# A change to a kernel

A Trainium2 kernel in raw Bass. Each change is traced through the code before it is run; then its result is given, and at the end why.

## The inputs

From the reference program:

~~~python
D_MODEL = 1024
BATCH = 1
SEQ = 512
DEPTH = 2
HEAD_DIM = 64
FOX_HEADS = (3 * D_MODEL) // (8 * HEAD_DIM)
FOX_WIDTH = FOX_HEADS * HEAD_DIM
DIFF_QK_DIM = 32
DIFF_V_DIM = 2 * DIFF_QK_DIM
DIFF_HEADS = D_MODEL // (4 * DIFF_V_DIM)
DIFF_WIDTH = DIFF_HEADS * DIFF_V_DIM
SGU_HEAD_DIM = 64
SGU_WIDTH = D_MODEL - FOX_WIDTH - DIFF_WIDTH
SGU_HEADS = SGU_WIDTH // SGU_HEAD_DIM
CHUNK = 128
Q_BLOCK = 128
IN_COLS = 3 * FOX_WIDTH + FOX_HEADS + 3 * DIFF_WIDTH + 2 * SGU_WIDTH
D_FF = 2816
ALPHA = (2 * DEPTH) ** 0.25
BETA = (8 * DEPTH) ** -0.25
LN_EPS = 1e-5
NEG_INF = -1e30
kernel_name = 'hybrid_fox_diff_sgu_macaron_deepnorm'
_drawn_inputs = setup_inputs
def setup_inputs(seed: int = 0) -> dict:
    key = jax.random.key(seed)
    ks = jax.random.split(key, 32)
    L, D, F = DEPTH, D_MODEL, D_FF
    def nrm(k, shape, scale):
        return jax.random.normal(k, shape, jnp.float32) * scale
    def gain(k, shape):
        return 1.0 + nrm(k, shape, 0.02)
    return {
        'x': nrm(ks[0], (BATCH, SEQ, D), 1.0),
        'ffn_a_w_gate': nrm(ks[1], (L, D, F), D ** -0.5),
        'ffn_a_w_up': nrm(ks[2], (L, D, F), D ** -0.5),
        'ffn_a_w_down': nrm(ks[3], (L, F, D), BETA * F ** -0.5),
        'norm_a_g': gain(ks[4], (L, D)),
        'norm_a_b': nrm(ks[5], (L, D), 0.02),
        'w_in': nrm(ks[6], (L, D, IN_COLS), D ** -0.5),
        'fox_f_bias': jax.random.uniform(ks[7], (L, FOX_HEADS), jnp.float32, 1.0, 4.0),
        'diff_lambda_q1': nrm(ks[8], (L, DIFF_QK_DIM), 0.1),
        'diff_lambda_k1': nrm(ks[9], (L, DIFF_QK_DIM), 0.1),
        'diff_lambda_q2': nrm(ks[10], (L, DIFF_QK_DIM), 0.1),
        'diff_lambda_k2': nrm(ks[11], (L, DIFF_QK_DIM), 0.1),
        'diff_norm_g': gain(ks[12], (L, DIFF_WIDTH)),
        'sgu_norm_g': gain(ks[13], (L, SGU_WIDTH)),
        'sgu_norm_b': nrm(ks[14], (L, SGU_WIDTH), 0.02),
        'sgu_w_s': nrm(ks[15], (L, SGU_HEADS, CHUNK, CHUNK), CHUNK ** -0.5),
        'sgu_b_s': 1.0 + nrm(ks[16], (L, SGU_HEADS, CHUNK), 0.1),
        'w_out': nrm(ks[17], (L, D, D), BETA * D ** -0.5),
        'norm_m_g': gain(ks[18], (L, D)),
        'norm_m_b': nrm(ks[19], (L, D), 0.02),
        'ffn_b_w_gate': nrm(ks[20], (L, D, F), D ** -0.5),
        'ffn_b_w_up': nrm(ks[21], (L, D, F), D ** -0.5),
        'ffn_b_w_down': nrm(ks[22], (L, F, D), BETA * F ** -0.5),
        'norm_b_g': gain(ks[23], (L, D)),
        'norm_b_b': nrm(ks[24], (L, D), 0.02),
    }
def setup_inputs(seed=0):
    import zlib
    import numpy as np
    out = dict(_drawn_inputs(seed))
    spreads = {}
    factors = {'diff_lambda_q1': 2.923,
     'diff_lambda_k1': 7.174,
     'diff_lambda_q2': 3.924,
     'diff_lambda_k2': 3.282,
     'diff_norm_g': 22.378,
     'sgu_norm_g': 32.903,
     'sgu_norm_b': 33.629,
     'sgu_b_s': 2.892}
    for name, (base, spread) in spreads.items():
        noise = np.random.default_rng([zlib.crc32(name.encode()), seed]).standard_normal(out[name].shape)
        drawn = base * np.exp(spread * noise) if base else spread * noise
        out[name] = __import__('jax').numpy.asarray(drawn.astype(out[name].dtype))
    for name, factor in factors.items():
        out[name] = (out[name] * factor).astype(out[name].dtype)
    return out
~~~

## The kernel

This version passes the check below. Parts that the changes do not touch are left out, as marked.

~~~python
from contextlib import ExitStack
import math
import numpy as np
import concourse.bass as bass
from concourse import mybir
ALU = mybir.AluOpType
ACT = mybir.ActivationFunctionType
F32 = mybir.dt.float32
F32R = mybir.dt.float32r
AX = mybir.AxisListType
P = 128
L = 2
D = 1024
# ... lines 14 to 17 left out
NPAIR = F // P // 2
# ... lines 19 to 40 left out
SLOT = 2 * D
# ... lines 42 to 44 left out
D_FFN, D_WO, D_FFN2, D_ALL = (int(x) for x in np.cumsum([0, NPAIR, 1, NPAIR]))
AU_FFN2, AU_ALL = A_WO, A_ALL - 1
BU_FFN2, BU_ALL = B_WO, B_ALL - 2
PLAIN = 2
SEVENS = NPAIR - PLAIN
# ... lines 50 to 77 left out
def build(nc, x_in, a_w, b_w, d_w, gb_row, gb_col, mix_row, mix_col, ws_in, lamv, out):
    ctx = ExitStack()
    with ctx:
# ... lines 81 to 87 left out
        raw = {s: sb(f"raw{s}", [P, SLOT]) for s in "ABD"}
# ... lines 89 to 145 left out
        landed = {s: sem(f"landed_{s}") for s in "ABD"}
# ... lines 147 to 176 left out
        t_ok = sem("t_ok")
        thi_ok = sem("thi_ok")
        tlo_ok = sem("tlo_ok")
# ... lines 180 to 187 left out
        m_done = sem("m_done")
# ... lines 189 to 228 left out
        rows_put = sem("rows_put")
# ... lines 230 to 283 left out
        tsum = mix[:, 0:3 * 512]
# ... lines 285 to 311 left out
        def _(sp):
            w_in_dram = {"A": a_w, "B": b_w, "D": d_w}
            def fill(s, n):
                if isinstance(n, int) and n == 0:
                    sp.dma_start(raw[s][:, :], w_in_dram[s][0, :, :]).then_inc(landed[s], 16)
                    return
                sp.wait_ge(lo_ok[s], n + AHEAD)
                sp.dma_start(raw[s][:, :], w_in_dram[s][bass.ds(n, 1), :, :].rearrange("a p n -> (a p) n")).then_inc(landed[s], 16)
# ... lines 320 to 326 left out
            def ffn(l, f):
                a0 = l * A_ALL + (A_FFN2 if f else A_FFN)
                b0 = l * B_ALL + (B_FFN2 if f else B_FFN)
                with sp.Fori(0, NPAIR - 1) as i:
                    fill("A", a0 + i + 1)
                    fill("B", b0 + i + 1)
                    fill("D", l * D_ALL + f * D_FFN2 + i + 1)
# ... lines 334 to 344 left out
            for l in range(L):
                fill("B", l * B_ALL)
                fill("D", l * D_ALL)
                if l == 0:
                    sp.wait_ge(pos_ok, 1 + DIFF_H)
                    for b in range(BODIES):
                        for h in range(2):
                            sp.dma_start(stacks[b, h, STACK - 1:STACK, 0:2, :],
                                         vals[0:1, 0:2, 0, 0:S].bitcast(F32)).then_inc(rows_put, 16)
                            if b in DIFF_AT:
                                i = 2 * DIFF_AT.index(b) + h
                                for m in range(2):
                                    sp.dma_start(stacks[b, h, STACK - 1:STACK, 2 + m, :],
                                                 brow[32 * i:32 * i + 1, :].bitcast(F32)).then_inc(rows_put, 16)
                ffn(l, 0)
                fill("B", l * B_ALL + B_NAT)
                fill("D", l * D_ALL + D_WO)
                sp.wait_ge(tlo_ok, (2 * l + 1) * SEVENS)
# ... lines 363 to 403 left out
                fill("D", l * D_ALL + D_FFN2)
# ... lines 405 to 414 left out
        def _(pool):
# ... lines 416 to 425 left out
            done(g.memset(mask, 0.0))
            done(g.memset(since[:, :], 1.0))
            for h in range(DIFF_H):
                done(g.memset(slopes[:, h:h + 1], -SLOPES[h]))
            done(g.memset(half[:, :], -0.5))
            done(g.memset(alpha[:, :], ALPHA))
            done(g.memset(eps[:, :], EPS))
            done(g.memset(mone[:, :], -1.0))
            done(g.memset(vals[0:1, 0:2, 0, 0:S].bitcast(F32), -1.0))
            done(g.memset(mv[:, :, :], 0.0))
            g.memset(rstd[:, :], 1.0).then_inc(rstd_ok, NT)
            g.memset(nmr[:, :], 0.0).then_inc(nmr_ok, NT)
            for l in range(L):
                done(g.memset(olam[:, l:l + 1], 1.0 - LAM_INIT[l]))
                done(g.memset(ilam[:, l:l + 1], LAM_INIT[l]))
            for p in range(BODIES):
                done(g.memset(qscale[:, p:p + 1], (HD // 2) ** -0.5 if p in DIFF_AT else HD ** -0.5))
            pool.wait_ge(const_ok, n)
            done(g.affine_select(out=mask, in_=mask, compare_op=ALU.is_ge, fill=NEG, base=0,
                                 pattern=[[-1, P]], channel_multiplier=1))
            done(g.affine_select(out=since[:, :], in_=since[:, :], compare_op=ALU.is_ge, fill=0.0, base=-3 * P,
                                 pattern=[[1, 7 * P]], channel_multiplier=-1))
            pool.wait_ge(const_ok, n)
            g.iota(pos, pattern=[[1, S]], base=0, channel_multiplier=0,
                   allow_small_or_imprecise_dtypes=True).then_inc(pos_ok, 1)
            assert n == CONSTS
            pool.wait_ge(pos_ok, 1)
            for h in range(DIFF_H):
                pool.wait_ge(pos_ok, 1 + h)
                g.tensor_tensor(brow[32 * h:32 * h + 1, :], pos, slopes[64:65, h:h + 1].broadcast_to([1, S]),
                                ALU.mult).then_inc(pos_ok, 1)
            pool.wait_ge(pos_ok, 1 + DIFF_H)
            def wait_here():
                g.tensor_tensor(idle[:, 1:2], eps[:, :], eps[:, :], ALU.add)
            def scale_gain(q):
                pool.wait_ge(gbr_landed, 16 * q + 16)
                for w in range(2):
                    g.tensor_tensor(gbr[:, w, :], gbr[:, w, :], alpha[:, :].broadcast_to([P, D]), ALU.mult).then_inc(rs_step, 1)
            def residual(l, j):
                q = 3 * l + j
                s0 = q * 7
                pool.wait_ge(rs_step, s0 + 2)
                pool.wait_ge(za_ok, 3 * q + 3)
                pool.wait_ge(zd_ok, q + 1)
                pool.wait_ge(x_ok, (q + 1) * 2 * NC)
                def gain(t):
                    g.tensor_tensor(res[:, t, :], nat[:, t, :], gbr[:, 0, :], ALU.mult).then_inc(rs_step, 1)
                def bias(t, k):
                    pool.wait_ge(rs_step, s0 + 2 + k)
                    g.tensor_tensor(res[:, t, :], res[:, t, :], gbr[:, 1, :], ALU.add).then_inc(res_ok, 1)
                def rest():
                    for t in range(NT):
                        bias(t, t + 1)
                    g.memset(idle[:, 2:3], 0.0).then_inc(rs_step, 1)
                if j == 1:
                    for t in range(NT):
                        gain(t)
                    return rest
                for h in (0, 2):
                    gain(h)
                    gain(h + 1)
                    bias(h, h + 1)
                    bias(h + 1, h + 2)
                g.memset(idle[:, 2:3], 0.0).then_inc(rs_step, 1)
            def root(v, out_, in_, step, k, ready, n_):
# ... lines 491 to 496 stand in the diff
                    pool.wait_ge(mv_ok, NT * q + t + 1)
                    g.tensor_tensor(ve[:, t:t + 1], mv[:, t, 1:2], eps[:, :], ALU.add).then_inc(ve_ok, 1)
                    g.tensor_tensor(nmr0[:, t:t + 1], mv[:, t, 0:1], mone[:, :], ALU.mult).then_inc(nmr_step, 1)
                    pool.wait_ge(ve_ok, NT * q + t + 1)
                    g.tensor_tensor(rstd[:, t:t + 1], ve[:, t:t + 1], half[:, 0:1], ALU.pow).then_inc(rstd_ok, 1)
                    pool.wait_ge(nmr_step, NT * q + t + 1)
                    pool.wait_ge(rstd_ok, NT * q + t + 5)
                    g.tensor_tensor(nmr[:, t:t + 1], nmr0[:, t:t + 1], rstd[:, t:t + 1], ALU.mult).then_inc(nmr_ok, 1)
            pool.wait_ge(x_landed, 16)
            wait_here()
            for l in range(L):
                if l == 0:
                    scale_gain(0)
# ... lines 510 to 515 stand in the diff
                wait_here()
                g.affine_select(out=wsr, in_=wsr, compare_op=ALU.is_ge, fill=0.0, base=0,
                                pattern=[[0, SGU_H], [1, P]], channel_multiplier=-1).then_inc(ws_tri, 1)
                pool.wait_ge(gmv_ok, NT * l + NT)
                root(gve[:, :], grs[:, :], gmv[:, :, 1], gve_ok, l + 1, grs_ok, NT)
                residual_rest()
                def half_lo(s, h, ready, n, lo_done):
                    pool.wait_ge(ready, n)
                    c = slice(h * D, h * D + D)
                    g.tensor_tensor(wlo[s][:, c], raw[s][:, c], whi[s][:, c].bitcast(F32), ALU.subtract).then_inc(lo_done, 1)
                def query_half(b):
                    half_lo("A", 0, qw_hi_ok, l * BODIES + b, qw_ok)
                def key_half(b):
                    half_lo("A", 1, hi_ok["A"], l * A_ALL + A_QK + b + 1, lo_ok["A"])
                def load_stack(b, h):
                    n = l * BODIES + b + 1
                    pool.wait_ge(q_put, 16 * 12 * n)
                    pool.wait_ge(k_put, 16 * 12 * n)
                    if b:
                        G = (b - 1) * STEPS + (h + 1) * NT - 1
                        pool.wait_ge(s_done[1 if is_diff(G) else 0], count(l, G, 1 if is_diff(G) else 0))
                    else:
                        pool.wait_ge(y_done, (l * Y_ALL + Y_WO) * 8 + AHEAD)
                    for lo, hi in ((STACK - 1, STACK), (0, STACK - 1)):
                        g.dma_start(stack[h][lo:hi, :, :], stacks[b, h, lo:hi, :, :]).then_inc(stacked[h], 16)
                def norm_root(p):
                    c = slice(p * STEPS, p * STEPS + STEPS)
                    pool.wait_ge(dms_ok, l * DIFF_P + p + 1)
                    root(dve_[:, c], drs[:, c], dms[:, c], dve_ok, l * DIFF_P + p + 1, drs_ok, STEPS)
                pool.wait_ge(rows_put, 16 * 18)
                pool.wait_ge(c_put, 16 * 2 * FOX_H * (l + 1))
                load_stack(0, 0)
                load_stack(0, 1)
                query_half(1)
                key_half(1)
                query_half(2)
                key_half(2)
                for h, lo_done in enumerate((None, lo_ok["B"])):
                    pool.wait_ge(hi_ok["B"], l * B_ALL + B_WO + 1)
                    c = slice(h * D, h * D + D)
                    ins = g.tensor_tensor(wlo["B"][:, c], raw["B"][:, c], whi["B"][:, c].bitcast(F32), ALU.subtract)
                    if lo_done:
                        ins.then_inc(lo_done, 1)
                for b in range(EARLY_BODY):
                    if b - 1 in DIFF_AT:
                        norm_root(DIFF_AT.index(b - 1))
                    load_stack(b + 1, 0)
                    query_half(b + 3)
                    load_stack(b + 1, 1)
                    key_half(b + 3)
                load_stack(BODIES - 1, 0)
                load_stack(BODIES - 1, 1)
                norm_root(DIFF_P - 1)
                pool.wait_ge(s_done[0], count(l, ALL - 1, 0))
                half_lo("D", 0, hi_ok["D"], l * D_ALL + D_WO + 1, dw_ok)
                half_lo("D", 1, hi_ok["D"], l * D_ALL + D_WO + 1, lo_ok["D"])
                half_lo("B", 0, hi_ok["B"], l * B_ALL + B_WO + 2, bw_ok)
                half_lo("B", 1, hi_ok["B"], l * B_ALL + B_WO + 2, lo_ok["B"])
                pool.wait_ge(hi_ok["A"], l * A_ALL + A_FFN2 + 1)
                g.tensor_tensor(wlo["A"][:, :], raw["A"][:, :], whi["A"][:, :].bitcast(F32),
                                ALU.subtract).then_inc(lo_ok["A"], 1)
                norm(l, 1)
                residual(l, 2)
# ... lines 579 to 584 stand in the diff
            g.tensor_tensor(nat[:, 0, :], nat[:, 0, :], gbr[:, 0, :], ALU.mult).then_inc(fin_pool, 1)
            pool.wait_ge(fin_pool, 1)
            g.tensor_tensor(nat[:, 0, :], nat[:, 0, :], gbr[:, 1, :], ALU.add).then_inc(fin_pool, 1)
        @block.scalar
        def _(act):
            a = nc.scalar
            def split(s, n):
                act.wait_ge(landed[s], n * 16 + 16)
                a.activation(whi[s][:, :], raw[s][:, :], ACT.Copy).then_inc(hi_ok[s], 1)
            def split_half(n, h, step):
                if h == 0:
                    act.wait_ge(landed["A"], n * 16 + 16)
                t = slice(h * D, h * D + D)
                a.activation(whi["A"][:, t], raw["A"][:, t], ACT.Copy).then_inc(step, 1)
            def turn_z(q, b_fill, y):
                act.wait_ge(gbc_landed, 16 * q + 16)
                for h in range(2):
                    for c in range(NC):
                        act.wait_ge(turned, q * NC + h * NT + c // 2 + 1)
                        if h == 1:
                            act.wait_ge(x_ok, q * 2 * NC + c + 1)
                        b = bank[HALF_BANKS[h][c // 2]]
                        a.activation(x32[c], b[:, (c % 2) * HALF:(c % 2) * HALF + HALF], ACT.Identity, bias=gbc[:, 1, c:c + 1],
                                     scale=gbc[:, 0, c:c + 1]).then_inc(x32_ok, 1)
                    if h == 0:
                        act.wait_ge(x2_landed, 16)
                        normalise(q, (2,))
                        act.wait_ge(y_done, y * 8 + AHEAD)
                        split("B", b_fill)
            def normalise(q, tiles):
                for t in tiles:
                    act.wait_ge(nmr_ok, NT * q + t + 1)
                    a.activation(nat[:, t, :], res[:, t, :], ACT.Identity, bias=nmr[:, t:t + 1],
                                 scale=rstd[:, t:t + 1]).then_inc(za_ok, 1)
            def ffn(l, f):
                turn_z(3 * l + 2 * f, l * B_ALL + f * B_FFN2, l * Y_ALL + f * Y_FFN2)
                def pair(i, last):
                    it = l * 2 * NPAIR + f * NPAIR + i
                    n = (2 * l + f) * PLAIN + last
                    if last:
                        act.wait_ge(m_done, (2 * l + f + 1) * SEVENS * 7)
                    else:
                        act.wait_ge(y_done, (l * Y_ALL + f * Y_FFN2) * 8 + AHEAD)
                    split("D", l * D_ALL + f * D_FFN2 + i)
                    act.wait_ge(used["A"], l * AU_ALL + f * AU_FFN2 + i + 1)
                    a.activation(silu["A"], bank[0][:, :], ACT.Silu).then_inc(silu_ok["A"], 1)
                    split("A", l * A_ALL + f * A_FFN2 + i + 1)
                    act.wait_ge(h32_ok["A"], it + 1 + AHEAD)
                    a.activation(hhi["A"], h32["A"], ACT.Copy).then_inc(hhi_ok["A"], 1)
                    act.wait_ge(used["B"], l * BU_ALL + f * BU_FFN2 + i + 1)
                    for h in range(2):
                        a.activation(silu["B"][:, h * 256:h * 256 + 256], bank[2][:, h * 256:h * 256 + 256],
                                     ACT.Silu).then_inc(silu_ok["B"], 1)
                    for h in range(2):
                        act.wait_ge(h32_ok["B"], it * 2 + h + 1 + AHEAD)
                        a.activation(hhi["B"][:, h * 256:h * 256 + 256], h32["B"][:, h * 256:h * 256 + 256],
                                     ACT.Copy).then_inc(hhi_ok["B"], 1)
                    if not last:
                        split("B", l * B_ALL + f * B_FFN2 + i + 1)
                def seven(j):
                    i = j + 1
                    it = l * 2 * NPAIR + f * NPAIR + i
                    n = (2 * l + f) * SEVENS + j
                    act.wait_ge(used["A"], l * AU_ALL + f * AU_FFN2 + i + 1)
                    a.activation(silu["A"], bank[0][:, :], ACT.Silu).then_inc(silu_ok["A"], 1)
                    split("A", l * A_ALL + f * A_FFN2 + i + 1)
                    act.wait_ge(h32_ok["A"], it + 1 + AHEAD)
                    a.activation(hi7[:, A_AT["A11"], :], h32["A"][:, 0:HALF], ACT.Copy).then_inc(a1_hi, 1)
                    act.wait_ge(s3_ok, n + 1)
                    a.activation(hi7[:, A_AT["S3"], :], sums[:, S_AT["S3"], :], ACT.Copy).then_inc(a1_hi, 1)
                    act.wait_ge(t_ok, 4 * n + 2)
                    split("D", l * D_ALL + f * D_FFN2 + i)
                    act.wait_ge(t_ok, 4 * n + 4)
                    a.activation(thi, tsum, ACT.Copy).then_inc(thi_ok, 1)
                    act.wait_ge(used["B"], l * BU_ALL + f * BU_FFN2 + i + 1)
                    for h in range(2):
                        a.activation(silu["B"][:, h * HALF:h * HALF + HALF], bank[2][:, h * HALF:h * HALF + HALF],
                                     ACT.Silu).then_inc(silu_ok["B"], 1)
                    act.wait_ge(h32_ok["B"], it * 2 + 2 + AHEAD)
                    a.activation(hi7[:, A_AT["A12"]:A_AT["A22"] + 1, :],
                                 h32["B"].rearrange("p (a n) -> p a n", a=2), ACT.Copy).then_inc(a2_hi, 1)
                    act.wait_ge(s12_ok, 2 * n + 2)
                    a.activation(hi7[:, A_AT["S1"]:A_AT["S2"] + 1, :],
                                 sums[:, S_AT["S1"]:S_AT["S2"] + 1, :], ACT.Copy).then_inc(s12_hi, 1)
                    act.wait_ge(s4_ok, n + 1)
                    a.activation(hi7[:, A_AT["S4"], :], sums[:, S_AT["S4"], :], ACT.Copy).then_inc(s4_hi, 1)
                    split("B", l * B_ALL + f * B_FFN2 + i + 1)
                pair(0, False)
                with act.Fori(0, SEVENS) as j:
                    seven(j)
                pair(NPAIR - 1, True)
                normalise(3 * l + 2 * f + 1, (0, 1))
            act.wait_ge(lam_step, 2)
            a.activation(lame[:, :, :], lams[:, :, :], ACT.Exp).then_inc(lame_ok, 1)
            split("A", 0)
            for l in range(L):
                ffn(l, 0)
                turn_z(3 * l + 1, l * B_ALL + B_NAT, l * Y_ALL + Y_WO)
                def query(b):
                    act.wait_ge(q_done, l * BODIES + b + 1)
                    if b:
                        act.wait_ge(q_put, 16 * 12 * (l * BODIES + b))
                    a.activation(stage(b)[0], bank[6][:, :], ACT.Copy, scale=qscale[:, b:b + 1]).then_inc(qhi_ok, 1)
                def key(b):
                    act.wait_ge(used["A"], l * AU_ALL + A_QKS[b] + 1)
                    if b:
                        act.wait_ge(k_put, 16 * 12 * (l * BODIES + b))
                    a.activation(stage(b)[2], bank[7][:, :], ACT.Copy).then_inc(khi_ok, 1)
                def query_half(b):
                    if b > 1:
                        act.wait_ge(q_done, l * BODIES + b)
                    split_half(l * A_ALL + A_QK + b, 0, qw_hi_ok)
                def key_half(b):
                    if b > 1:
                        act.wait_ge(used["A"], l * AU_ALL + A_QK + b)
                    split_half(l * A_ALL + A_QK + b, 1, hi_ok["A"])
                act.wait_ge(used["A"], l * AU_ALL + A_NATS[0] + 1)
                split("A", l * A_ALL + A_QKS[0])
                for j in range(NPROJ):
                    lo, at, n_ = V_PARTS[j]
                    if j == NPROJ - 1:
                        act.wait_ge(used["A"], l * AU_ALL + A_NATS[j] + 1)
                        query_half(1)
                        key_half(1)
                    act.wait_ge(used["B"], l * BU_ALL + B_NAT + j + 1)
                    if j < NPROJ - 1:
                        split("B", l * B_ALL + B_NAT + j + 1)
                    act.wait_ge(used["A"], l * AU_ALL + A_NATS[j] + 1)
                    if j == 1:
                        split("A", l * A_ALL + A_NATS[2])
                    if j == 0:
                        act.wait_ge(rows_put, 16 * 18)
                        act.wait_ge(rs_step, (3 * l + 1) * 7 + 2 + NT)
                    for t in range(NT):
                        src = bank[t + NAT_BANK[j]]
                        if j == 0:
                            a.activation(nat[:, t, 0:SGU_W], src[:, 0:SGU_W], ACT.Gelu_apprx_tanh).then_inc(gate_ok, 1)
                        elif j == 1:
                            a.activation(nat[:, t, Y_SGU:Y_SGU + SGU_W], src[:, 0:SGU_W], ACT.Gelu_apprx_tanh)
                        a.activation(vhi[:, t, at:at + n_], src[:, lo:lo + n_], ACT.Copy).then_inc(vhi_ok, 1)
                    if j == 0:
                        act.wait_ge(ws_tri, l + 1)
# ... lines 727 to 759 left out
                def wo_half(s, n, h):
                    act.wait_ge(landed[s], n * 16 + 16)
                    c = slice(h * D, h * D + D)
                    ins = a.activation(whi[s][:, c], raw[s][:, c], ACT.Copy)
# ... lines 764 to 773 left out
                for G in range(ALL):
# ... lines 775 to 787 left out
                    if b == BODIES - 1:
                        if k in LATE_TURNS:
                            y_hi(LATE_TURNS[k])
                        if k in (NT, NT + 1):
                            act.wait_ge(s_done[0], count(l, ALL - STEPS + NT - 1, 0))
                            wo_half("D", l * D_ALL + D_WO, k - NT)
# ... lines 794 to 803 left out
        def _(pe):
# ... lines 805 to 868 left out
            def down(l, f, i, only=range(8)):
                n = (2 * l + f) * PLAIN + (i > 0)
                if only[0] == 0 and i:
                    pe.wait_ge(m_free, (2 * l + f + 1) * SEVENS * 7 + AHEAD)
                pe.wait_ge(lo_ok["D"], l * D_ALL + f * D_FFN2 + i + 1 + AHEAD)
# ... lines 874 to 878 left out
            def seventh(n, d, k):
# ... lines 880 to 883 left out
                if k == 1:
                    pe.wait_ge(tlo_ok, n + 1)
# ... lines 886 to 900 left out
                ins.then_inc(m_done, 1)
# ... lines 902 to 916 left out
            def late_weights(l, n):
                pe.wait_ge(yt_ok, l * NC + len(EARLY) + n + 1)
                ready, at = [(dw_ok, l + 1), (lo_ok["D"], l * D_ALL + D_WO + 1 + AHEAD),
# ... lines 920 to 928 left out
            def ffn(l, f):
# ... lines 930 to 955 left out
                with pe.Fori(0, SEVENS) as j:
                    gate_up("B", j + 1)
                    gate_up("A", j + 2, between=lambda k: seventh((2 * l + f) * SEVENS + j,
                                                                  l * D_ALL + f * D_FFN2 + j + 1, k))
# ... lines 960 to 1172 left out
        def _(dve):
# ... lines 1174 to 1176 left out
            def split(s, n):
                dve.wait_ge(hi_ok[s], n + 1)
                v.tensor_tensor(wlo[s][:, :], raw[s][:, :], f32(whi[s][:, :]), ALU.subtract).then_inc(lo_ok[s], 1)
            def half_chunk(q, h, c):
# ... lines 1181 to 1185 left out
                if c >= 1:
                    dve.wait_ge(xhi_ok, n)
                    v.tensor_tensor(xlo[:, c - 1, t], x32[c - 1], f32(xhi[:, c - 1, t]), ALU.subtract).then_inc(x_ok, 1)
            def turn(q, b_fill, begun):
                for h in range(2):
                    for c in range(begun if h == 0 else 0, NC + 1):
                        half_chunk(q, h, c)
                        if h == 0 and c == (5 if begun else 4):
# ... lines 1194 to 1196 left out
                            v.tensor_scalar(nat[:, last, :], res[:, last, :], mv[:, last, 0:1], rstd[:, last:last + 1],
                                            ALU.subtract, ALU.mult).then_inc(zd_ok, 1)
# ... lines 1199 to 1202 left out
                r = res[:, t, hf * 512:hf * 512 + 512]
                v.scalar_tensor_tensor(out=r, in0=bank[b][:, :], scalar=scale, in1=r,
                                       op0=ALU.mult, op1=ALU.add).then_inc(step, 1)
            def add(y, o, scale):
                dve.wait_ge(y_done, y * 8 + o + 1 + AHEAD)
                accumulate(o, (LATE_BANK[o] if y % Y_ALL == Y_WO else 4 + o % 4) if isinstance(y, int) else 4 + o % 4, scale, y_free)
            def add_outputs(y, scale, tiles):
                dve.wait_ge(y_free, y * 8 + 4)
                for o in range(8):
                    if o % 2 == 0:
                        dve.wait_ge(res_ok, tiles + o // 2 + 1)
                    add(y, o, scale)
            def last_outputs(l, j, y, scale):
                q = 3 * l + j
                dve.wait_ge(y_free, y * 8 + 4)
                def stats(o):
                    t, hf = divmod(o, 2)
                    dve.wait_ge(y_free, y * 8 + 4 + o + 1)
                    v.bn_stats(st[:, t, hf, :], res[:, t, hf * 512:hf * 512 + 512]).then_inc(st_ok, 1)
                    if hf == 1:
                        dve.wait_ge(st_ok, q * 8 + o + 1)
                        wait_here(6 + t)
                        v.bn_aggr(mv[:, t, :], st[:, t, :, :].rearrange("p a n -> p (a n)")).then_inc(mv_ok, 1)
                for o in range(4):
                    add(y, o, scale)
                    if o >= 1:
                        stats(o - 1)
                stats(3)
                ends = (l, j) == (L - 1, 2)
                late = 8 if ends else 8 - HELD
                for o in range(4, late):
                    add(y, o, scale)
                    if o >= 5:
                        stats(o - 1)
                if not ends:
                    stats(late - 1)
                    half_chunk(q + 1, 0, 0)
                    half_chunk(q + 1, 0, 1)
                    for o in range(late, 8):
                        add(y, o, scale)
                        half_chunk(q + 1, 0, 2 + o - late)
                    for c in range(2 + HELD, 4):
                        half_chunk(q + 1, 0, c)
                    for o in range(late, 8):
                        stats(o)
                else:
                    stats(7)
            def ffn(l, f):
                turn(3 * l + 2 * f, l * B_ALL + f * B_FFN2, 4 if l + f else 0)
                def pair(i):
                    it = l * 2 * NPAIR + f * NPAIR + i
                    n = (2 * l + f) * PLAIN + (i > 0)
                    split("D", l * D_ALL + f * D_FFN2 + i)
                    dve.wait_ge(silu_ok["A"], it + 1)
                    v.tensor_tensor(h32["A"], silu["A"], bank[1][:, :], ALU.mult).then_inc(h32_ok["A"], 1)
                    split("A", l * A_ALL + f * A_FFN2 + i + 1)
                    dve.wait_ge(hhi_ok["A"], n + 1 + AHEAD)
                    v.tensor_tensor(hlo["A"], h32["A"], f32(hhi["A"]), ALU.subtract).then_inc(h_ok["A"], 1)
                    if i:
                        fold(4)
                    for h in range(2):
                        t = slice(h * 256, h * 256 + 256)
                        dve.wait_ge(silu_ok["B"], it * 2 + h + 1)
                        v.tensor_tensor(h32["B"][:, t], silu["B"][:, t], bank[3][:, t], ALU.mult).then_inc(h32_ok["B"], 1)
                    for h in range(2):
# ... lines 1268 to 1285 stand in the diff
                    to = res[:, t:t + 2, c:c + 512] if k >= 4 else sum_q[k]
                    v.scalar_tensor_tensor(out=to, in0=psum[:, 4 + k % 2 * 2:6 + k % 2 * 2, :], scalar=0.5 * sign, in1=to,
                                           op0=ALU.mult, op1=ALU.add).then_inc(m_free, 1)
                def fold(k):
                    q = 2 * l + f
                    c11, c21 = res[:, 0:2, 0:512], res[:, 2:4, 0:512]
                    c12, c22 = res[:, 0:2, 512:1024], res[:, 2:4, 512:1024]
                    m1, m5, m6, m7 = sum_q[0], sum_q[2], sum_q[3], sum_q[1]
                    def add_to(y, x, after=None):
                        if after is not None:
                            dve.wait_ge(fold_ok, q * 8 + after)
                        v.tensor_tensor(y, y, x, ALU.add).then_inc(fold_ok, 1)
                    if k == 0:
                        dve.wait_ge(m_free, (q + 1) * SEVENS * 7 - 3 + AHEAD)
                        add_to(m6, m1)
                    elif k == 1:
                        add_to(m7, m6, 1)
                    elif k == 2:
                        add_to(m6, m5)
                    elif k == 3:
                        dve.wait_ge(m_free, (q + 1) * SEVENS * 7 - 1 + AHEAD)
                        add_to(c21, m7, 2)
                    else:
                        add_to(m7, m5)
                        dve.wait_ge(m_free, (q + 1) * SEVENS * 7 + AHEAD)
                        add_to(c12, m6, 3)
                        add_to(c22, m7, 5)
                        add_to(c11, m1)
                def seven(j, more=True):
                    i = j + 1
                    it = l * 2 * NPAIR + f * NPAIR + i
                    n = (2 * l + f) * SEVENS + j
                    d = l * D_ALL + f * D_FFN2 + i
                    a11, a21, a12, a22 = (h32[s][:, h * HALF:h * HALF + HALF] for s in "AB" for h in range(2))
                    s1, s2, s3, s4 = (sums[:, S_AT[k], :] for k in ("S1", "S2", "S3", "S4"))
                    def low(k, raw_, n_=1):
                        c = slice(A_AT[k], A_AT[k] + n_)
                        return v.tensor_tensor(lo7[:, c, :], raw_, f32(hi7[:, c, :]), ALU.subtract)
                    dve.wait_ge(silu_ok["A"], it + 1)
                    v.tensor_tensor(h32["A"], silu["A"], bank[1][:, :], ALU.mult).then_inc(h32_ok["A"], 1)
                    dve.wait_ge(h32_ok["A"], it + 1 + AHEAD)
                    v.tensor_tensor(s3, a11, a21, ALU.subtract).then_inc(s3_ok, 1)
                    split("A", l * A_ALL + f * A_FFN2 + i + 1)
                    dve.wait_ge(a1_hi, 2 * n + 2)
                    low("A11", a11.rearrange("p (a n) -> p a n", a=1))
                    low("S3", sums[:, S_AT["S3"]:S_AT["S3"] + 1, :]).then_inc(a1_lo, 1)
                    split("D", d)
                    dve.wait_ge(thi_ok, n + 1)
                    v.tensor_tensor(tlo, tsum, f32(thi), ALU.subtract).then_inc(tlo_ok, 1)
                    for h in range(2):
                        t = slice(h * HALF, h * HALF + HALF)
                        dve.wait_ge(silu_ok["B"], it * 2 + h + 1)
                        v.tensor_tensor(h32["B"][:, t], silu["B"][:, t], bank[3][:, t], ALU.mult).then_inc(h32_ok["B"], 1)
                    dve.wait_ge(h32_ok["B"], it * 2 + 2 + AHEAD)
                    v.tensor_tensor(s1, a21, a22, ALU.add).then_inc(s12_ok, 1)
                    dve.wait_ge(s12_ok, 2 * n + 1)
                    v.tensor_tensor(s2, s1, a11, ALU.subtract).then_inc(s12_ok, 1)
                    dve.wait_ge(s12_ok, 2 * n + 2)
                    v.tensor_tensor(s4, a12, s2, ALU.subtract).then_inc(s4_ok, 1)
                    dve.wait_ge(s12_hi, n + 1)
                    low("S1", sums[:, S_AT["S1"]:S_AT["S2"] + 1, :], 2).then_inc(s12_lo, 1)
                    gather(n, 0)
                    dve.wait_ge(a2_hi, n + 1)
                    low("A12", h32["B"].rearrange("p (a n) -> p a n", a=2), 2).then_inc(a2_lo, 1)
# ... lines 1350 to 1360 stand in the diff
                        if not more:
                            fold(k - 4)
                        gather(n, k)
                    if not more:
                        fold(3)
# ... lines 1366 to 1375 stand in the diff
                seven(SEVENS - 1, False)
                pair(NPAIR - 1)
                last_outputs(l, 2 * f, l * Y_ALL + f * Y_FFN2 + 1, 0.5)
            def wait_here(i):
                v.memset(idle[0:1, i:i + 1], 0.0)
            for b in range(4):
                v.memset(free[0:1, b:b + 1], 0.0).then_inc(y_free, 1)
            for b in range(2):
                v.memset(free[0:1, 4 + b:5 + b], 0.0).then_inc(za_ok, 1)
            counted_ahead = [y_ok, lo_ok["A"], lo_ok["B"], lo_ok["D"], y_done, h32_ok["A"], h32_ok["B"], hhi_ok["A"],
                             hhi_ok["B"], nat_free["A"], nat_free["B"], pv_done, o_ok, m_free]
            for b, counted in enumerate(counted_ahead):
                v.memset(ahead[0:1, b:b + 1], 0.0).then_inc(counted, AHEAD)
            dve.wait_ge(lam_landed, 16)
            v.tensor_tensor(lamp[:, :, :, 0, :], lamp[:, :, :, 0, :], lamp[:, :, :, 1, :], ALU.mult).then_inc(lam_step, 1)
            dve.wait_ge(lam_step, 1)
            v.tensor_reduce(lams[:, :, :], lamp[:, :, :, 0, :], AX.X, ALU.add).then_inc(lam_step, 1)
            dve.wait_ge(lame_ok, 1)
            v.tensor_tensor(nlam[:, :], lame[:, :, 1], lame[:, :, 0], ALU.subtract).then_inc(lam_step, 1)
            dve.wait_ge(lam_step, 3)
            dve.wait_ge(const_ok, CONSTS)
            v.tensor_tensor(nlam[:, :], nlam[:, :], ilam[:, :], ALU.subtract).then_inc(lam_step, 1)
            split("A", 0)
            v.tensor_copy(maskr[:, :], mask)
            v.tensor_copy(identr[:, :], ident[:, :])
            dve.wait_ge(pos_ok, 1 + DIFF_H)
            dve.wait_ge(lam_step, 4)
            for l in range(L):
                ffn(l, 0)
                turn(3 * l + 1, l * B_ALL + B_NAT, 4)
                dve.wait_ge(mix_landed, l * 32 + 32)
                v.tensor_copy(nlam1[:, :], nlam[:, bass.ds(l, 1)]).then_inc(nlam1_ok, 1)
                v.tensor_scalar(diff_g, diff_g, olam[:, bass.ds(l, 1)], None, ALU.mult).then_inc(dgs_ok, 1)
                split("A", l * A_ALL + A_QKS[0])
                split("B", l * B_ALL + B_NAT + 1)
                def query(b):
                    dve.wait_ge(qhi_ok, l * BODIES + b + 1)
                    v.scalar_tensor_tensor(out=stage(b)[1], in0=bank[6][:, :], scalar=qscale[:, b:b + 1],
                                           in1=f32(stage(b)[0]), op0=ALU.mult, op1=ALU.subtract).then_inc(qk_ok, 1)
                def key(b):
                    dve.wait_ge(khi_ok, l * BODIES + b + 1)
                    v.tensor_tensor(stage(b)[3], bank[7][:, :], f32(stage(b)[2]), ALU.subtract).then_inc(qk_ok, 1)
                def values(j):
                    lo, at, n_ = V_PARTS[j]
                    for t in range(NT):
                        src = bank[t + NAT_BANK[j]]
                        dve.wait_ge(vhi_ok, l * 3 * NT + j * NT + t + 1)
                        if j == 0:
                            v.tensor_tensor(flog[:, t, :], src[:, F_AT:F_AT + FOX_H], f_bias, ALU.add).then_inc(f_ok, 1)
                        v.tensor_tensor(vlo[:, t, at:at + n_], src[:, lo:lo + n_], f32(vhi[:, t, at:at + n_]),
                                        ALU.subtract).then_inc(nat_free["AAB"[j]], 1)
                values(0)
                dve.wait_ge(f_ok, l * NT + NT)
                v.scalar_tensor_tensor(out=fneg[:, :, :], in0=flog[:, :, :], scalar=-1.0, in1=flog[:, :, :],
                                       op0=ALU.mult, op1=ALU.min).then_inc(fneg_ok, 1)
                dve.wait_ge(gate_ok, l * NT + NT)
                for t in range(NT):
                    v.bn_stats(gst[:, t, :], nat[:, t, 0:SGU_W]).then_inc(gst_ok, 1)
                query(0)
                dve.wait_ge(gst_ok, l * NT + NT)
                wait_here(4)
                for t in range(NT):
                    v.bn_aggr(gmv[:, t, :], gst[:, t, :]).then_inc(gmv_ok, 1)
                dve.wait_ge(wshi_ok, l + 1)
                v.tensor_tensor(wslo, wsr, f32(wshi), ALU.subtract).then_inc(wslo_ok, 1)
                split("A", l * A_ALL + A_NATS[1])
                key(0)
                dve.wait_ge(fln_ok, l + 1)
                v.scalar_tensor_tensor(out=lf[:, :, :], in0=flog[:, :, :], scalar=0.0, in1=fln[:, :, :],
                                       op0=ALU.min, op1=ALU.subtract).then_inc(lf_ok, 1)
                dve.wait_ge(grs_ok, l + 1)
                for t in range(NT):
                    v.tensor_scalar(nat[:, t, 0:SGU_W], nat[:, t, 0:SGU_W], gmv[:, t, 0:1], grs[:, t:t + 1],
                                    ALU.subtract, ALU.mult).then_inc(gn_ok, 1)
# ... lines 1450 to 1456 left out
                v.tensor_tensor(glo, nat[:, :, 0:SGU_W], f32(ghi), ALU.subtract).then_inc(glo_ok, 1)
                dve.wait_ge(chi_ok, l + 1)
                v.tensor_tensor(brow[32:32 + FOX_H, :], bank[4][0:FOX_H, :], f32(brow[0:FOX_H, :]),
                                ALU.subtract).then_inc(c_ok, 1)
# ... lines 1461 to 1471 left out
                def y_lo(i):
# ... lines 1473 to 1475 left out
                    v.tensor_tensor(xlo[:, c, :], bank[b][:, :], f32(xhi[:, c, :]), ALU.subtract).then_inc(yt_ok, 1)
# ... lines 1477 to 1529 left out
                def p_lo(G):
                    w_ = (G % NT + 1) * P
                    dve.wait_ge(pthi_ok, l * ALL + G + 1)
                    v.tensor_tensor(ptlo[G % 2][:, 0:w_], bank[4 + G % 2][:, 0:w_], f32(pthi[G % 2][:, 0:w_]),
                                    ALU.subtract).then_inc(pt_ok, 1)
# ... lines 1535 to 1585 left out
            for n, t in enumerate((1, 2, 3)):
# ... lines 1587 to 1589 left out
                v.scalar_tensor_tensor(out=nat[:, t, :], in0=res[:, t, :], scalar=mv[:, t, 0:1], in1=gbr[:, 0, :],
                                       op0=ALU.subtract, op1=ALU.mult).then_inc(fin_step, 1)
# ... lines 1592 to 1654 left out
~~~

## The check

Each version is built for the chip and then run in the instruction-level simulator with its race detector on. The run must end, and the outputs must be finite and agree with the reference within bounds. A version can fail by a data race, a semaphore race, a deadlock, NaN or inf, wrong values, a read of memory that it has not written, or a refusal by the build. The simulator fills memory that was never written with NaN and refuses most reads of bytes that still belong to an earlier tile.

## Change 1, to the kernel above

~~~diff
--- before.py
+++ after.py
@@ -491,6 +491,23 @@
                 g.tensor_tensor(v, in_, eps[:, :].broadcast_to([P, n_]), ALU.add).then_inc(step, 1)
                 pool.wait_ge(step, k)
                 g.tensor_tensor(out_, v, half[:, 0:n_], ALU.pow).then_inc(ready, 1)
+            def weight_sums(n, d):
+                b12, b11, b21, b22 = (raw["D"][:, i * 512:i * 512 + 512] for i in range(4))
+                t2, t3, t4 = (tsum[:, i * 512:i * 512 + 512] for i in range(3))
+                pool.wait_ge(landed["D"], d * 16 + 16)
+                g.tensor_tensor(t3, b22, b12, ALU.subtract).then_inc(t_ok, 1)
+                g.tensor_tensor(b12, b12, b11, ALU.subtract).then_inc(t_ok, 1)
+                pool.wait_ge(t_ok, 4 * n + 2)
+                g.tensor_tensor(t2, b22, b12, ALU.subtract).then_inc(t_ok, 1)
+                pool.wait_ge(t_ok, 4 * n + 3)
+                g.tensor_tensor(t4, t2, b21, ALU.subtract).then_inc(t_ok, 1)
+            def all_weight_sums(l, f):
+                n, d = (2 * l + f) * SEVENS, l * D_ALL + f * D_FFN2 + 1
+                weight_sums(n, d)
+                with pool.Fori(1, SEVENS) as j:
+                    pool.wait_ge(tlo_ok, n + j)
+                    pool.wait_ge(m_done, (n + j) * 7 - 4)
+                    weight_sums(n + j, d + j)
             def norm(l, j):
                 q = 3 * l + j
                 for t in range(NT):
@@ -510,6 +527,7 @@
                 residual(l, 0)
                 g.memset(nat[:, :, :], 0.0).then_inc(q_zero, 1)
                 scale_gain(3 * l + 1)
+                all_weight_sums(l, 0)
                 norm(l, 0)
                 residual_rest = residual(l, 1)
                 pool.wait_ge(ws_landed, 16 * l + 16)
@@ -579,6 +597,7 @@
                 g.memset(nat[:, :, :], 0.0).then_inc(q_zero, 1)
                 if l < L - 1:
                     scale_gain(3 * l + 3)
+                all_weight_sums(l, 1)
                 norm(l, 2)
             pool.wait_ge(gbr_landed, 16 * 3 * L + 16)
             pool.wait_ge(za_ok, 3 * 3 * L + 1)
@@ -1268,18 +1287,6 @@
                         t = slice(h * 256, h * 256 + 256)
                         dve.wait_ge(hhi_ok["B"], n * 2 + h + 1 + AHEAD)
                         v.tensor_tensor(hlo["B"][:, t], h32["B"][:, t], f32(hhi["B"][:, t]), ALU.subtract).then_inc(h_ok["B"], 1)
-                def weight_sums(n, d, k):
-                    b12, b11, b21, b22 = (raw["D"][:, i * 512:i * 512 + 512] for i in range(4))
-                    t2, t3, t4 = (tsum[:, i * 512:i * 512 + 512] for i in range(3))
-                    if k == 0:
-                        dve.wait_ge(landed["D"], d * 16 + 16)
-                        v.tensor_tensor(t3, b22, b12, ALU.subtract).then_inc(t_ok, 1)
-                        v.tensor_tensor(b12, b12, b11, ALU.subtract).then_inc(t_ok, 1)
-                    else:
-                        dve.wait_ge(t_ok, 4 * n + 2)
-                        v.tensor_tensor(t2, b22, b12, ALU.subtract).then_inc(t_ok, 1)
-                        dve.wait_ge(t_ok, 4 * n + 3)
-                        v.tensor_tensor(t4, t2, b21, ALU.subtract).then_inc(t_ok, 1)
                 def gather(n, k):
                     dve.wait_ge(m_done, n * 7 + k + 1)
                     t, c, sign = {4: (0, 0, 1), 5: (2, 0, -1), 6: (0, 512, 1)}.get(k, (0, 0, 1))
@@ -1350,11 +1357,7 @@
                     dve.wait_ge(s4_hi, n + 1)
                     low("S4", sums[:, S_AT["S4"]:S_AT["S4"] + 1, :]).then_inc(s4_lo, 1)
                     gather(n, 1)
-                    if more:
-                        weight_sums(n + 1, d + 1, 0)
                     gather(n, 2)
-                    if more:
-                        weight_sums(n + 1, d + 1, 1)
                     gather(n, 3)
                     split("B", l * B_ALL + f * B_FFN2 + i + 1)
                     for k in range(4, 7):
@@ -1366,10 +1369,6 @@
                 pair(0)
                 add_outputs(l * Y_ALL + f * Y_FFN2, 0.5, NT * (3 * l + 2 * f))
                 split("B", l * B_ALL + f * B_FFN2 + 1)
-                if (l, f) == (0, 0):
-                    dve.wait_ge(rows_put, 16 * 18)
-                for k in range(2):
-                    weight_sums((2 * l + f) * SEVENS, l * D_ALL + f * D_FFN2 + 1, k)
                 dve.wait_ge(q_zero, 2 * l + f + 1)
                 with dve.Fori(0, SEVENS - 1) as j:
                     seven(j)
~~~

### Trace

1. Hunks in diff order.
 - Pool gains `weight_sums(n, d)`: reads and writes `raw["D"]`, writes `tsum`, waits `landed["D"]`, increments `t_ok` four times.
 - Pool gains `all_weight_sums(l, f)`: a first call, then `pool.Fori(1, SEVENS)` with waits on `tlo_ok` and `m_done`.
 - Pool calls it after `scale_gain(3 * l + 1)` and before `norm(l, 0)`.
 - Pool calls it again before `norm(l, 2)`.
 - Vector loses its `weight_sums`, whose writes and waits were the same, split by `k`.
 - In `seven`, the two `if more:` calls go.
 - In Vector's `ffn`, the `dve.wait_ge(rows_put, 16 * 18)` for (0, 0) and the first `weight_sums` calls go.

2. Are the operands legal on Pool? All four operations are `tensor_tensor` subtracts over slices of `raw["D"]` and of `tsum`, which is `mix[:, 0:3 * 512]`. `raw` comes from `sb(...)`, and `mix` receives a Pool-safe use only if it is SBUF; the printed `tlo` and `thi` code reads it beside SBUF operands and PSUM is always named `bank`. Pool already subtracts from `raw["D"]` in `half_lo`. The widths are 512 on both sides, so shapes agree.

3. Data dependencies inside one call, n = 0, d = 1. `landed["D"]` must reach 32, which covers fill 1. `t3` reads `b12`, then the next subtract overwrites `b12` in place with no wait between them, the same pair that Vector ran in the version that passed. The wait for `t_ok` 2 precedes `t2`, and `t_ok` 3 precedes `t4`. Scalar's `split("D", ...)` waits for `t_ok` at `4 * n + 2`, so it reads the changed `b12`; its `thi` copy waits for 4. These closing waits have moved intact.

4. Middle and last trips. For j = 1 in the first block: `tlo_ok` 1, `m_done` 3, `landed["D"]` 48, then `t_ok` goes from 4 to 8. Does overwriting `tsum` hit a reader? Scalar's copy to `thi` precedes Vector's `tlo` subtract through `thi_ok`, and that subtract increments `tlo_ok`, so both reads are finished. Does Scalar then overwrite `thi` under the PE? Its own wait for `used["A"]` at the head of `seven`, which the change leaves alone, comes after the PE's seven products of the trip before; beside it, the old code placed the second half after `gather(n, 2)`, which waits for `m_done` at `n * 7 + 3`, and the new wait is `(n + 1) * 7 - 4`, also `n * 7 + 3`. The same floor holds for the last trip, j = SEVENS - 1, leaving `t_ok` at 4 * SEVENS. The next block starts with n = SEVENS, so counts stay continuous.

5. Does the ring of waits turn? For j = 1, `tlo_ok` 1 needs Vector's trip 0, fed by `t_ok` 4 from the first call. `m_done` 3 needs the PE's trip 0, which needs `tlo_ok` 1 and the products. `landed["D"]` 48 needs `lo_ok["D"]` at 2 + AHEAD, given by Vector's `split("D", d)` in trip 0. None waits on Pool's later trip. `gather(0, 3)` in Vector no longer stands behind a wait on `t_ok`.

6. Does Pool arrive at the call in time? Before it stand `residual(l, 0)`, which needs the turn, and `scale_gain(1)`, which waits for `gbr_landed` 32. The load behind `gbr_landed` is left out. Were SP to issue it only after its fill loop, Pool would stall before any `t_ok` and the fills would stop. That order is not printed, so it remains a risk without a finding. `norm(l, 0)` comes later than before, but it feeds the statistics after the sevens, and no printed seven waits on it.

7. Second feed-forward block, f = 1. Pool's first wait is `landed["D"]` for `D_FFN2 + 1`. That fill waits for `lo_ok["D"]` from Vector's `pair(0)` split of FFN2, which follows Vector's mixer work and its turn in program order. So the reuse of `mix` there is still preceded by Vector's mixer instructions. A stale `tsum` write under a mixer read by Vector is closed by that chain.

8. The waits that go with the removed blocks. The `landed` and `t_ok` waits move to Pool. The `rows_put` wait, 16 * 18 = 288, moves nowhere. What does it guard? SP issues 18 DMAs that read `vals[0:1, 0:2, 0, 0:S]` and `brow[32 * i:32 * i + 1, :]` into `stacks`, each adding 16 to `rows_put`. The wait stood immediately before the first writes of `tsum`, only at (0, 0), the one time those DMAs are issued. Placing it there makes sense if the scratch that the sevens write shares bytes with `brow` or `vals`; `tsum` is an alias over `mix`. The lines giving the addresses of `brow` and `vals` are left out, so this overlap is read from the guard and is not seen directly.

9. Does another line restore the order? The remaining `rows_put` waits are Scalar's at `j == 0` in the mixer and Pool's before `load_stack(0, 0)`, both after the whole block. Pool's wait for `landed["D"]` 32 shows that fill 1 finished. SP issued that fill after the row DMAs; the Trainium skill's DMA page states that completion is not FIFO per issuing engine, but also that within one queue of one SDMA engine an earlier descriptor has finished reading when a later one completes, so fill 1 may cover the row reads if it uses every engine that they use, which is not worked out here. `lo_ok["D"]` behind that fill comes from fill 0, issued before the row DMAs. `pos_ok` covers Pool's writing of `brow` and what Pool wrote before it, not the row reads. So no printed wait on `rows_put` itself orders the row reads with the first `tsum` writes, nor with Scalar's `thi` write or Vector's sums that used to inherit the wait.

10. Weighing. The arithmetic, the loop floors and the semaphore counts carry over. The lost `rows_put` wait is the strongest suspicion: a write into scratch that no wait on `rows_put` now precedes, met at the first `weight_sums` of layer 0. In time the small DMAs would probably be done, so values might be right, but a detector that goes by ordering would report it if the bytes overlap and nothing else orders the reads. The hidden `gbr` load leaves a lesser chance of deadlock. The forecast is a data race, with the unseen overlap as its main doubt.

Verdict before the run: it fails with a data race (chance of passing: 25 in 100).

### Result

The version deadlocked.

~~~text
DeadlockException: Deadlock detected!
simulate(): machine quiescent with 12 timeline(s) still parked — deadlock:
  Core 0: PL waits for SP, SP waits for PL.
  The program has branches, so an instruction said to be still to come may never run.
  Core 0: PL is stuck at I-691 (TensorTensor, kernel.py:463): gbr_landed (Sem113) is 16 and must be >= 32. SP I-105 (DMACopy, kernel.py:323) would add 16, but comes 6 instructions after I-97, where SP is stuck; 5 more instructions would add to it.
  Core 0: SP is stuck at I-97 (DMACopy, kernel.py:319): lo_ok_D (Sem108) is 2 and must be >= 3. PL I-876 (TensorTensor, kernel.py:543) would add 1, but comes 103 instructions after I-691, where PL is stuck; 16 more instructions would add to it.
  Core 0: PE is stuck at I-3330 (EventSemaphore, just before kernel.py:831): lo_ok_D (Sem108) is 2 and must be >= 
~~~

## Trying a fix

Step 6 named this risk: Pool's `scale_gain(1)` wants `gbr_landed` 32, whose load comes after I-97, where SP wants `lo_ok_D` 3 and has 2. The sums must precede both gain scalings. Mended beside it: the lost `rows_put` wait, and `raw["D"]` freed at `t_ok` `4 * n + 2`.

~~~diff
--- before.py
+++ after.py
@@ -526,7 +526,9 @@
                     scale_gain(0)
                 residual(l, 0)
+                if l == 0:
+                    pool.wait_ge(rows_put, 16 * 18)
                 g.memset(nat[:, :, :], 0.0).then_inc(q_zero, 1)
+                all_weight_sums(l, 0)
                 scale_gain(3 * l + 1)
-                all_weight_sums(l, 0)
                 norm(l, 0)
                 residual_rest = residual(l, 1)
@@ -596,7 +598,7 @@
                 residual(l, 2)
                 g.memset(nat[:, :, :], 0.0).then_inc(q_zero, 1)
+                all_weight_sums(l, 1)
                 if l < L - 1:
                     scale_gain(3 * l + 3)
-                all_weight_sums(l, 1)
                 norm(l, 2)
             pool.wait_ge(gbr_landed, 16 * 3 * L + 16)
@@ -672,5 +674,5 @@
                     act.wait_ge(s3_ok, n + 1)
                     a.activation(hi7[:, A_AT["S3"], :], sums[:, S_AT["S3"], :], ACT.Copy).then_inc(a1_hi, 1)
-                    act.wait_ge(t_ok, 4 * n + 2)
+                    act.wait_ge(t_ok, 4 * n + 4)
                     split("D", l * D_ALL + f * D_FFN2 + i)
                     act.wait_ge(t_ok, 4 * n + 4)
~~~

Pool's sums no longer stand behind a gain load, so SP's fills advance. `rows_put` before `q_zero` orders the row reads before Pool's sums and Vector's sevens. Waiting for `4 * n + 4` puts Pool's last read of `raw["D"]` before Scalar's split, Vector's split and the refill; Pool's four sums need nothing from that split. The counts stay as they were. Left-out aliases of `mix` and left-out waits are the remaining risk, and a modest one. Chance of passing: 82 in 100.

The patched version passed the check.

The run confirms that putting the sums first cures the deadlock; the patched version was not run on a chip. The `rows_put` wait guesses at a left-out overlap; it holds Pool's clear of `nat`, and so `q_zero`, for the row DMAs. The `t_ok` edit gives up overlap of Scalar's split with `t2` and `t4`, and leaves the next wait redundant. No run tested the `rows_put` hunk alone, nor the second gain move alone. The sums do still stand behind earlier gain loads, such as the one that `scale_gain(0)` waits for; the patch takes away only the wait for the next load, which SP issues after the fills.

## Why change 1 failed

The rule comes from the code: in-order waits on one engine must not precede the work that lets their producer advance. Before the change Vector raised `t_ok`, so Pool could sit in `scale_gain` while SP finished its fills. The link from Pool's queued sums through Scalar's and Vector's splits of D to SP is read from the code, since the message names a later Pool adder. A chip would hang too.

The trace in hindsight. Step 6 met the right place, then left it as "a risk without a finding". Printed lines bound the load. `scale_gain` scales the one `gbr` in place, so load 1 must follow `residual(0, 0)`. That waits for `x_ok` 16, which needs Scalar's second half of `turn_z`, after `split("B", ...)` of fill 0. SP issues that fill, then fill 0 of D and the row DMAs, and enters the `Fori` of fills with no `gbr` load printed between, so an SP load likely belongs after the loop. Step 5 began its ring at the first call and omitted this wait. Step 6 also says that `norm(l, 0)` feeds the statistics; it waits for `mv_ok` and reads them.

Step 2's "PSUM is always named `bank`" is false, since `gather` reads `psum[...]`; its conclusion does not suffer.

Step 7's first wait holds inside `all_weight_sums` only. For l = 0 the step passes over `scale_gain(3)`, whose wait comes before the call.

Step 3's "closing waits have moved intact" missed that Scalar's split at `4 * n + 2` can let Vector's split and SP's refill overtake Pool's `t2` and `t4` reads of `raw["D"]`. Vector's own order formerly prevented this. The patched version closes it, but no run showed this race.

Step 8 guessed an overlap, and step 10 weighed that guess above the deadlock that the run met. The patched version restores the `rows_put` wait, so its pass does not tell whether the overlap exists.

To carry over. When work moves to another in-order engine, check every wait queued before it there for a producer that needs the moved work. Recheck too any consumer wait that relied on the old engine's program order.
